# Two-layer hybrid recurrent and attention block with gated feed-forward layers

A Trainium2 kernel in raw Bass, and a series of changes to it. Each change is traced through the code, then its result is given.

The kernel keeps 256 tokens feature-major in `xT` and runs a recurrent layer (mLSTM, gated linear recurrence, S5) and then an attention layer, each followed by a feed-forward part. The sync engine streams weight units through the four slots of `ring`, the tensor engine multiplies them into PSUM banks, and the scalar and vector engines empty the banks; `landed`, `consumed` and `drained`, one semaphore per slot, order these steps. In `down()` the tensor engine runs eight rounds that fill banks 4 and 5 in turn from four units each, and the vector engine adds each bank into one tile of `xT` and raises `down_drained[b]`. A norm passes from the scalar engine's squares through `norm_squared` to the tensor engine's sums, then through `norm_summed`, `norm_mean` and `norm_rooted` to the vector engine's scaling. The `Count` objects compute their thresholds from a base, a running count, a loop index and an amount per round.

## The inputs

The reference program's inputs, by name, type and shape:

~~~text
x: float32 [1, 256, 2048]
mix_norm: float32 [1, 2048]
w_in: float32 [1, 2048, 12040]
s5_lam_re: float32 [1, 32, 64]
s5_lam_im: float32 [1, 32, 64]
s5_log_dt: float32 [1, 32]
s5_b_re: float32 [1, 32, 64, 16]
s5_b_im: float32 [1, 32, 64, 16]
s5_c_re: float32 [1, 32, 16, 64]
s5_c_im: float32 [1, 32, 16, 64]
s5_d: float32 [1, 512]
s5_w_glu: float32 [1, 512, 512]
s5_b_glu: float32 [1, 512]
hg_lower_bounds: float32 [1, 768]
hg_norm: float32 [1, 768]
ml_conv_w: float32 [1, 4, 768]
ml_conv_b: float32 [1, 768]
ml_w_qk: float32 [1, 4, 192, 384]
ml_b_ig: float32 [1, 4]
ml_b_fg: float32 [1, 4]
ml_norm: float32 [1, 768]
w_branch: float32 [1, 2048, 2048]
w_out: float32 [1, 2048, 2048]
ffn_norm: float32 [1, 2048]
ffn_w_up: float32 [1, 2048, 11264]
ffn_conv_w: float32 [1, 3, 11264]
ffn_conv_b: float32 [1, 11264]
ffn_w_down: float32 [1, 5632, 2048]
final_norm: float32 [2048]
g_mix_2: float32 [1, 2048]
w_in_2: float32 [1, 2048, 8256]
b_gate_2: float32 [1, 4096]
g_cq_2: float32 [1, 512]
w_uq_2: float32 [1, 512, 1536]
g_ckv_2: float32 [1, 512]
w_ukv_2: float32 [1, 512, 2048]
g_q_nope_2: float32 [1, 128]
g_q_rope_2: float32 [1, 64]
g_k_nope_2: float32 [1, 128]
g_k_rope_2: float32 [1, 64]
g_q_dil_2: float32 [1, 128]
g_k_dil_2: float32 [1, 128]
w_o_mla_2: float32 [1, 1024, 2048]
w_o_dil_2: float32 [1, 1024, 2048]
w_o_2: float32 [1, 2048, 2048]
g_ffn_2: float32 [1, 2048]
w_gate_up_2: float32 [1, 2048, 11264]
w_down_2: float32 [1, 5632, 2048]
~~~

## The kernel

This version passes the check below. Parts that the changes do not touch are left out, as marked.

~~~python
from contextlib import ExitStack
import numpy as np
import concourse.bass as bass
from concourse import mybir
F32 = mybir.dt.float32
I32 = mybir.dt.int32
ALU = mybir.AluOpType
ACT = mybir.ActivationFunctionType
AX = mybir.AxisListType
P = 128
T = 256
TB = T // P
D = 2048
KT = D // P
EPS = 1e-6
RING = 4
UNIT = KT * P
S5_TILES = 4
S5_STATES = 16
S5_STEPS = 8
HG = 6
ML = 4
ML_DH = 192
ML_TILES = 6
FF = 5632
FF_TILES = FF // P
DOWN = FF_TILES // 4
HEADS = 8
SLOPES = [2.0 ** -(h + 1) for h in range(HEADS)]
MASKED = -1e30
TWO_PI = 2 * np.pi
PI_HI, PI_MID = 6.28125, 0.0019350051879882812
PI_LO = TWO_PI - PI_HI - PI_MID
ROUND = 1.5 * 2 ** 23
PI_IN = 3.1415925
VEC = [("mix_norm", 16), ("final_norm", 16), ("ffn_norm", 16), ("g_mix", 16), ("g_ffn", 16),
# ... lines 37 to 44 left out
VCOLS = _n
U0, CX0, F0, O0, Q0, OG0 = 0, 4, 10, 16, 22, 28
M_TILES = 34
PIECES = []
# ... lines 49 to 52 left out
class Count:
    def __init__(self, sem):
        self.sem, self.base, self.i, self.per, self.k = sem, 0, None, 0, 0
    def add(self, n=1):
        self.k += n
    def value(self):
        if self.i is None or self.per == 0:
            return self.base + self.k
        return self.i * self.per + (self.base + self.k)
    def enter(self, i, per):
        self.base, self.k, self.i, self.per = self.base + self.k, 0, i, per
    def leave(self, rounds):
        assert self.k == self.per, (self.k, self.per)
        self.base, self.k, self.i, self.per = self.base + self.per * rounds, 0, None, 0
class Units:
    def __init__(self, landed, consumed, drained):
        self.pos = 0
        self.landed = [Count(s) for s in landed]
        self.consumed = [Count(s) for s in consumed]
        self.drained = [Count(s) for s in drained]
    def next(self, drained=True):
        s = self.pos % RING
        self.pos += 1
        self.landed[s].add(16)
        before, free = self.consumed[s].value(), self.drained[s].value()
        self.consumed[s].add()
        if drained:
            self.drained[s].add()
        return s, self.landed[s].value(), before, self.consumed[s].value(), free
    def enter(self, i, turns=1, drained=1):
        for c in self.landed:
            c.enter(i, 16 * turns)
        for c in self.consumed:
            c.enter(i, turns)
        for c in self.drained:
            c.enter(i, turns * drained)
    def leave(self, n):
        for c in self.landed + self.consumed + self.drained:
            c.leave(n)
    def skip(self, n, drained=True):
        for _ in range(n):
            self.next(drained)
    def all_drained(self):
        return [(c.sem, c.value()) for c in self.drained]
def build(nc, t, out):
    with ExitStack() as ctx:
        def sb(name, shape, dt=F32):
            return ctx.enter_context(nc.sbuf_tensor(name, shape, dt))
        ring = sb("ring", [P, RING, UNIT])
        xT = sb("xT", [P, KT, T])
        hT = sb("hT", [P, KT, T])
        vec = sb("vec", [P, VCOLS])
        cst = sb("cst", [P, 5, P])
        sel = sb("sel", [ML, ML, P])
        w_if = sb("w_if", [P, KT, 8])
        ones = sb("ones", [P, P])
        acol = sb("acol", [P, TB, ML])
        lb = sb("lb", [P, 4, HG])
        s5c = sb("s5c", [P, 16, S5_STATES])
        s5p = sb("s5p", [P, S5_STEPS, 3, S5_STATES])
        small = sb("small", [P, 2, 8])
        xms = sb("xms", [P, T])
        xrs = sb("xrs", [P, T])
        xtmp = sb("xtmp", [P, T])
        ARENA = nc.sbuf_bytes_remaining // 4 // 16 * 16
        arena = sb("arena", [P, ARENA])
        def tiles(at, n):
            assert at + n * T <= ARENA, (at + n * T, ARENA)
            return arena[:, at:at + n * T].rearrange("p (k t) -> p k t", t=T)
        MT = tiles(0, M_TILES)
        VN = arena[:, 34 * T:46 * T].rearrange("p (b h c) -> p b h c", b=TB, c=P)
        G = tiles(46 * T, 48)
        W = 94 * T
        CA, QH, KH = tiles(W, 6), tiles(W + 6 * T, 6), tiles(W + 12 * T, 6)
        rows = arena[0:ML, W + 18 * T:W + 24 * T].rearrange("p (k t) -> p k t", t=T)
        MB, TH = tiles(W + 24 * T, 4), tiles(W + 28 * T, 4)
        PM = arena[:, W:W + 6 * T].rearrange("p (h c) -> p h c", h=ML)
        HH, MSQ, MMS, MRS = CA, QH, KH[:, 0:4], MB
        HK, HPR, HX1 = tiles(W, 6), tiles(W + 6 * T, 6), tiles(W + 12 * T, 6)
        HX0, HF, HQ = MT[:, CX0:CX0 + 6], MT[:, F0:F0 + 6], MT[:, Q0:Q0 + 6]
        PD = tiles(W + 18 * T, 6)
        PO = arena[:, W + 24 * T:W + 27 * T].rearrange("p (h c) -> p h c", h=HG)
        HRS = tiles(W, 6)
        hmask = arena[:, W + 32 * T:W + 36 * T].bitcast(I32).rearrange("p (l c) -> p l c", l=8)
        HO, HSQ, HMS = HX1, HX0, HF
        SR = tiles(W, S5_STATES)
        SI = tiles(OG0 * T, S5_STATES)
        pads = arena[:, W + 16 * T:W + 22 * T].rearrange("p (n c) -> p n c", n=4)
        GA = tiles(W + 24 * T, 4)
        ACTS = tiles(0, FF_TILES)
        cv = tiles(46 * T, 8)
        P2 = tiles(0, 26)
        VD = arena[:, 26 * T:34 * T].rearrange("p (b h c) -> p b h c", b=TB, c=P)
        G2 = tiles(34 * T, 32)
        QN, QR, KN = tiles(66 * T, 8), tiles(74 * T, 4), tiles(78 * T, 8)
        VM = arena[:, 86 * T:94 * T].rearrange("p (b h c) -> p b h c", b=TB, c=P)
        SQ, MS, RS = tiles(94 * T, 8), tiles(102 * T, 8), tiles(110 * T, 8)
        band = tiles(118 * T, 6)
        CQ, CKV, KR = P2[:, 0:4], P2[:, 4:8], P2[:, 8:10]
        QD, KD = P2[:, 10:18], P2[:, 18:26]
        OA = P2[:, 0:8]
        ES = [SQ[:, 0:2], SQ[:, 2:4]]
        PS = [SQ[:, 4:6], SQ[:, 6:8]]
        BS = [MS[:, 0:2], MS[:, 2:4]]
        bank = [ctx.enter_context(nc.psum_tensor(f"bank{i}", [P, 2, T], F32)) for i in range(8)]
        bank_row = [b[:].rearrange("p a t -> p (a t)") for b in bank]
        def sem(name):
            return ctx.enter_context(nc.semaphore(name))
        landed = [sem(f"unit_landed{s}") for s in range(RING)]
        consumed = [sem(f"unit_consumed{s}") for s in range(RING)]
        drained = [sem(f"bank_drained{s}") for s in range(RING)]
        x_landed, vec_landed, cst_landed = sem("x_landed"), sem("vec_landed"), sem("cst_landed")
        hmask_landed, band_landed, x_stored = sem("hmask_landed"), sem("band_landed"), sem("x_stored")
        ones_set = sem("ones_set")
        dve_chain, act_chain = sem("dve_chain"), sem("act_chain")
        norm_squared, norm_summed = sem("norm_squared"), sem("norm_summed")
        norm_mean, norm_rooted, norm_done = sem("norm_mean"), sem("norm_rooted"), sem("norm_done")
        conv_ready, conv_act, qk_ready = sem("ml_conv_ready"), sem("ml_conv_act"), sem("ml_qk_ready")
        if_summed, rows_abs, rows_log, rows_ready, rows_thr = (sem("ml_if_summed"), sem("ml_rows_abs"),
                                                               sem("ml_rows_log"), sem("ml_rows_ready"),
                                                               sem("ml_rows_threshold"))
        cast_done, cast_taken = sem("ml_broadcast_done"), sem("ml_broadcast_taken")
        ml_scored, ml_arg, ml_exp, ml_p = sem("ml_scored"), sem("ml_arg"), sem("ml_exp"), sem("ml_p")
        ml_den, ml_rden, ml_num, ml_h = sem("ml_den"), sem("ml_rden"), sem("ml_num"), sem("ml_h")
        ml_done = sem("ml_done")
        hg_x, hg_scored, hg_taken, hg_out, hg_kept = (sem("hg_x"), sem("hg_scored"), sem("hg_taken"),
                                                      sem("hg_out"), sem("hg_kept"))
        hg_done = sem("hg_done")
        lb_arg, lb_exp = sem("hg_bound_arg"), sem("hg_bound_exp")
        s5_arg, s5_fn = sem("s5_arg"), sem("s5_function")
        s5_fed, s5_in, s5_states = sem("s5_fed"), sem("s5_input_kept"), sem("s5_states")
        s5_pre, s5_gelu = sem("s5_pre"), sem("s5_gelu")
        s5_gate, s5_done = sem("s5_gate"), sem("s5_done")
        silu_pair, ff_done = sem("silu_pair"), sem("ff_act_done")
        down_drained = [sem(f"down_drained{b}") for b in range(2)]
        at_scored, at_max, at_exp, at_p = sem("at_scored"), sem("at_max"), sem("at_exp"), sem("at_p")
        at_turned, at_pt, at_out, at_kept = sem("at_turned"), sem("at_pt"), sem("at_out"), sem("at_kept")
        at_bias, at_sum = sem("at_bias"), sem("at_biased")
        block = ctx.enter_context(nc.Block())
        def v(name, n=0, rows_=P):
            c = VAT[name] + n
            return vec[0:rows_, c:c + 1]
        def all_tiles(sq, n):
            return [[(ones[:], sq[:, k]) for k in range(n)]]
        def each_tile(sq, n):
            return [[(ones[:], sq[:, k])] for k in range(n)]
        blk32, ident, causal = cst[:, 0], cst[:, 1], cst[:, 2]
        NORMS = [
            dict(src=xT, sq=hT, ms=xms, rs=xrs, groups=all_tiles(hT, KT), n=D),
            dict(src=HH, sq=MSQ, ms=MMS, rs=MRS, n=ML_DH, groups=[
                [(cst[:, 3 + a // 64] if b - a < P else ones[:], MSQ[:, k]) for k, a, b, _ in PIECES[h]]
                for h in range(ML)]),
            dict(src=HO, sq=HSQ, ms=HMS, rs=HRS, groups=each_tile(HSQ, HG), n=P),
            dict(src=xT, sq=hT, ms=xms, rs=xrs, groups=all_tiles(hT, KT), n=D),
            dict(src=xT, sq=hT, ms=xms, rs=xrs, groups=all_tiles(hT, KT), n=D),
            dict(src=xT, sq=hT, ms=xms, rs=xrs, groups=all_tiles(hT, KT), n=D),
            dict(src=CQ, sq=SQ[:, 0:4], ms=MS[:, 0:1], rs=RS[:, 0:1], groups=all_tiles(SQ, 4), n=512),
            dict(src=CKV, sq=SQ[:, 0:4], ms=MS[:, 0:1], rs=RS[:, 0:1], groups=all_tiles(SQ, 4), n=512),
            dict(src=KR, sq=SQ[:, 0:2], ms=MS[:, 0:1], rs=RS[:, 0:1], n=64,
                 groups=[[(blk32, SQ[:, 0]), (blk32, SQ[:, 1])]]),
            dict(src=QD, sq=SQ, ms=MS, rs=RS, groups=each_tile(SQ, HEADS), n=P),
            dict(src=KD, sq=SQ, ms=MS, rs=RS, groups=each_tile(SQ, HEADS), n=P),
            dict(src=QN, sq=SQ, ms=MS, rs=RS, groups=each_tile(SQ, HEADS), n=P),
            dict(src=QR, sq=SQ[:, 0:4], ms=MS[:, 0:2], rs=RS[:, 0:2], n=64,
                 groups=[[(blk32, SQ[:, g]), (blk32, SQ[:, 2 + g])] for g in range(2)]),
            dict(src=KN, sq=SQ, ms=MS, rs=RS, groups=each_tile(SQ, HEADS), n=P),
            dict(src=xT, sq=hT, ms=xms, rs=xrs, groups=all_tiles(hT, KT), n=D),
        ]
        @block.sync
        def _(sp):
            units = Units(landed, consumed, drained)
            sp.dma_start(xT[:], t["xT"]).then_inc(x_landed, 16)
            sp.dma_start(vec[:], t["vec"]).then_inc(vec_landed, 16)
            def load(src, cols=UNIT):
                s, _, before, _, _ = units.next(False)
                if not isinstance(before, int) or before > 0:
                    sp.wait_ge(consumed[s], before)
                sp.dma_start(ring[:, s, 0:cols], src).then_inc(landed[s], 16)
            def stream(src, rounds, cols=UNIT):
                with sp.Fori(0, rounds) as i:
                    units.enter(i, drained=0)
                    for j in range(RING):
                        load(src[i * RING + j], cols)
                units.leave(rounds)
            w = t["w_mix"]
            for j in range(RING):
                load(w[j])
            sp.dma_start(cst[:], t["cst"]).then_inc(cst_landed, 16)
            sp.dma_start(sel[:], t["sel"]).then_inc(cst_landed, 16)
            sp.dma_start(w_if[:], t["w_if"]).then_inc(cst_landed, 16)
            sp.dma_start(hmask, t["hmask"]).then_inc(hmask_landed, 16)
            for j in range(RING, 10):
                load(w[j])
            stream(w[10:46], 9)
            for part in range(2):
                load(t["w_qk"][part], 8 * ML_DH)
            stream(t["w_gates"][0:24], 6)
            for part in range(2):
                load(t["s5_b"][part])
            stream(t["w_gates"][24:48], 6)
            for part in range(2):
                load(t["s5_c"][part])
            load(t["w_glu"][0])
            stream(t["w_branch"], 4)
            stream(t["w_out"], 4)
            stream(t["w_up"], 22)
            stream(t["w_down"], 16, DOWN * P)
            stream(t["w_in2"][0:24], 6)
            sp.wait_ge(norm_done, 6)
            sp.dma_start(band, t["band"]).then_inc(band_landed, 16)
            for j in (24, 25):
                load(t["w_in2"][j])
            stream(t["w_in2"][26:34], 2)
            for j in range(3):
                load(t["w_uq"][j])
            for j in range(4):
                load(t["w_ukv"][j])
            stream(t["w_in2"][34:66], 8)
            stream(t["w_mix2"], 4)
            stream(t["w_o2"], 4)
            stream(t["w_up2"], 22)
            stream(t["w_down2"], 16, DOWN * P)
            for b in range(2):
                sp.wait_ge(down_drained[b], 16)
            sp.dma_start(out, xT[:]).then_inc(x_stored, 16)
            sp.wait_ge(x_stored, 16)
        @block.tensor
        def _(pe):
            units = Units(landed, consumed, drained)
            down_free = [Count(s) for s in down_drained]
            norm = [0]
            def mm(o, lhsT, rhs, first=True, last=True):
                return nc.tensor.matmul(o, lhsT, rhs, start=first, stop=last)
            def take():
                s, there, _, _, _ = units.next(False)
                pe.wait_ge(landed[s], there)
                return s
            def unit(body):
                s, there, _, _, free = units.next()
                pe.wait_ge(landed[s], there)
                if not isinstance(free, int) or free > 0:
                    pe.wait_ge(drained[s], free)
                body(s).then_inc(consumed[s], 1)
            def rounds(n, body):
                with pe.Fori(0, n) as i:
                    units.enter(i)
                    for j in range(RING):
                        unit(body)
                units.leave(n)
            def project(s):
                for k in range(KT):
                    last = mm(bank[s][:, 0], ring[:, s, k * P:(k + 1) * P], hT[:, k], k == 0, k == KT - 1)
                return last
            def project_tokens(s):
                for b in range(TB):
                    for k in range(KT):
                        last = mm(bank[s][:, b, 0:P], hT[:, k, b * P:(b + 1) * P], ring[:, s, k * P:(k + 1) * P],
                                  k == 0, k == KT - 1)
                return last
            def drained_all():
                for s, n in units.all_drained():
                    pe.wait_ge(s, n)
            def sum_squares():
                n = NORMS[norm[0]]
                norm[0] += 1
                pe.wait_ge(norm_squared, norm[0])
                for g, parts in enumerate(n["groups"]):
                    for k, (one, sq) in enumerate(parts):
                        last = mm(bank[4 + g // 2][:, g % 2], one, sq, k == 0, k == len(parts) - 1)
                last.then_inc(norm_summed, 1)
            def banks_back():
                pe.wait_ge(norm_mean, norm[0])
            def down():
                with pe.Fori(0, 8) as i:
                    units.enter(i, turns=2, drained=0)
                    for c in down_free:
                        c.enter(i, 1)
                    for b in range(2):
                        pe.wait_ge(down_drained[b], down_free[b].value())
                        down_free[b].add()
                        for q in range(4):
                            s = take()
                            for k in range(DOWN):
                                last = mm(bank[4 + b][:, 0], ring[:, s, k * P:(k + 1) * P], ACTS[:, q * DOWN + k],
                                          q == 0 and k == 0, q == 3 and k == DOWN - 1)
                            last.then_inc(consumed[s], 1)
                units.leave(8)
                for c in down_free:
                    c.leave(8)
            pe.wait_ge(ones_set, 1)
# ... lines 343 to 349 left out
            for g in range(2):
                for k in range(KT):
                    last = mm(bank[7][0:ML, g], w_if[:, k, g * ML:(g + 1) * ML], hT[:, k], k == 0, k == KT - 1)
            last.then_inc(if_summed, 1)
            pe.wait_ge(conv_act, 1)
# ... lines 355 to 403 left out
            for lvl in range(9):
# ... lines 405 to 407 left out
                X = [HX0, HX1][lvl % 2]
# ... lines 409 to 456 left out
            Y = [MT[:, U0 + k] for k in range(4)] + [HQ[:, k] for k in range(6)] + [MT[:, O0 + k] for k in range(6)]
            def branches(s):
                for o, lo, hi in ((bank[s][:, 0], 0, 4), (bank[s][:, 1], 4, 10), (bank[4 + s][:, 0], 10, 16)):
                    for k in range(lo, hi):
                        last = mm(o, ring[:, s, k * P:(k + 1) * P], Y[k], k == lo, k == hi - 1)
                return last
# ... lines 463 to 468 left out
            rounds(22, project)
            pe.wait_ge(ff_done, FF_TILES)
            down()
            sum_squares()
# ... lines 473 to 483 left out
            def latent(src):
                def body(s):
                    for o in range(4):
                        for k in range(4):
                            c = (o * 4 + k) * P
                            last = mm(bank[s if o < 2 else 4 + s][:, o % 2], ring[:, s, c:c + P], src[:, k],
                                      k == 0, k == 3)
                    return last
                return body
            def latent_tokens(s):
                for b in range(TB):
                    for k in range(4):
                        last = mm(bank_row[s + 4 * b], CKV[:, k, b * P:(b + 1) * P],
                                  ring[:, s, k * 512:(k + 1) * 512], k == 0, k == 3)
                return last
# ... lines 499 to 546 left out
            def branches2(s):
                for half, y in enumerate((OA, QD)):
                    for k in range(HEADS):
                        c = (half * HEADS + k) * P
                        last = mm(bank[s][:, half], ring[:, s, c:c + P], y[:, k], k == 0, k == HEADS - 1)
                return last
# ... lines 553 to 562 left out
        def _(act):
# ... lines 564 to 566 left out
            A = nc.scalar.activation
            def link(ins):
                ins.then_inc(act_chain, 1)
                chain.add()
                act.wait_ge(act_chain, chain.value())
            def drain(body):
                s, _, _, there, _ = units.next()
                act.wait_ge(consumed[s], there)
                body(s).then_inc(drained[s], 1)
            def rounds(n, body):
                with act.Fori(0, n) as i:
                    units.enter(i)
                    for j in range(RING):
                        drain(lambda s: body(s, i * RING + j))
                units.leave(n)
            def skip(n, turns=1, kept=True):
                units.skip(n * RING * turns, kept)
            def square():
                n = NORMS[norm[0]]
                norm[0] += 1
                if norm[0] > 1:
                    act.wait_ge(norm_done, norm[0] - 1)
                A(n["sq"][:] if n["sq"] is hT else n["sq"], n["src"][:] if n["src"] is xT else n["src"],
                  ACT.Square).then_inc(norm_squared, 1)
            def root():
                n = NORMS[norm[0] - 1]
                act.wait_ge(norm_mean, norm[0])
                m, r = ((n[k][:] if n[k] in (xms, xrs) else n[k]) for k in ("ms", "rs"))
                A(r, m, ACT.Sqrt).then_inc(norm_rooted, 1)
            def drained_all():
                for s, n in units.all_drained():
                    act.wait_ge(s, n)
# ... lines 599 to 616 left out
            def gates(at, n):
                def body(s, m):
                    if isinstance(m, int):
                        return A(G[:, at + m], bank[s][:, 0], ACT.Sigmoid)
                    return A(G[:, bass.ds(m + at, 1)], bank[s][:, 0:1], ACT.Sigmoid)
                rounds(n, body)
# ... lines 623 to 654 left out
            gates(16, 1)
            act.wait_ge(hg_out, 1)
            for j in range(3):
                last = A(HO[:, 2 * j:2 * j + 2], bank[4 + j][:], ACT.Copy)
            link(last)
            square()
            gates(20, 1)
            root()
            units.next(False)
            _s, _, _, last_fed, _ = units.next(False)
            for n in range(S5_STATES):
                if n < S5_STATES - 1:
                    act.wait_ge(s5_fed, n + 1)
                else:
                    act.wait_ge(consumed[_s], last_fed)
                A(SR[:, n], bank[4 + n % 4][:, 0], ACT.Copy)
                A(SI[:, n], bank[4 + n % 4][:, 1], ACT.Copy).then_inc(s5_in, 1)
            gates(24, 6)
            units.next(False)
            units.next(False)
            act.wait_ge(s5_pre, 1)
            A(GA, GA, ACT.Gelu_apprx_tanh).then_inc(s5_gelu, 1)
            s, _, _, there, _ = units.next(False)
            act.wait_ge(consumed[s], there)
            for f in range(S5_TILES):
                last = A(MT[:, U0 + f], bank[4 + f // 2][:, f % 2], ACT.Sigmoid, bias=v("b_glu", f))
            last.then_inc(s5_gate, 1)
            skip(8)
            drained_all()
            square()
            root()
            with act.Fori(0, 22) as i:
                units.enter(i)
                for j in range(2):
                    s, _, _, _, free = units.next()
                    units.next()
                    act.wait_ge(drained[s], free + 1)
                    A(cv[:, 2 * j], cv[:, 2 * j], ACT.Silu).then_inc(silu_pair, 1)
            units.leave(22)
            skip(16, kept=False)
            for b in range(2):
                act.wait_ge(down_drained[b], 8)
            square()
            root()
            square()
            root()
            rounds(6, lambda s, n: A(P2[:, bass.ds(n, 1)], bank[s][:, 0:1], ACT.Copy))
            for j in (24, 25):
                drain(lambda s: A(P2[:, j], bank[s][:, 0], ACT.Copy))
            rounds(2, lambda s, n: A(VD[:, :, bass.ds(n, 1)].rearrange("p a b c -> p a (b c)"),
                                     bank[s][:, :, 0:P], ACT.Copy))
            drained_all()
            square()
            root()
            square()
            root()
            def two_banks(a, b):
                def body(s):
                    A(a, bank[s][:], ACT.Copy)
                    return A(b, bank[4 + s][:], ACT.Copy)
                return body
            def tokens(j):
                def body(s):
                    A(VM[:, 0, 4 * j:4 * j + 4].rearrange("p h c -> p (h c)"), bank_row[s], ACT.Copy)
                    return A(VM[:, 1, 4 * j:4 * j + 4].rearrange("p h c -> p (h c)"), bank_row[4 + s], ACT.Copy)
                return body
            for dst, j in ((QN, 0), (QN, 1), (QR, 0), (KN, 0), (KN, 1)):
                drain(two_banks(dst[:, 4 * j:4 * j + 2], dst[:, 4 * j + 2:4 * j + 4]))
            for j in range(2):
                drain(tokens(j))
            drained_all()
            def gates2(at, n):
                for j in range(RING * n):
                    drain(lambda s: A(G2[:, at + j], bank[s][:, 0], ACT.Sigmoid, bias=v("b_gate", at + j)))
            at = 0
            for j in range(6):
                square()
                root()
                if j in (0, 2, 4):
                    gates2(at, 1)
                    at += RING
            act.wait_ge(band_landed, 16)
            for h in range(2 * HEADS):
# ... lines 738 to 744 left out
                if h < HEADS:
                    for b in range(TB):
                        last = A(e[:, b], bank[4 + h % 2][:, b], ACT.Exp, bias=small[:, h % 2, 2 + b:3 + b],
                                 scale=192 ** -0.5, accum_out=small[:, h % 2, 4 + b:5 + b])
                else:
                    for b in range(TB):
                        last = A(e[:, b], e[:, b], ACT.Exp, bias=small[:, h % 2, 2 + b:3 + b])
                last.then_inc(at_exp, 1)
                if HEADS <= h < 2 * HEADS - 2:
# ... lines 754 to 777 left out
        def _(dve):
            V = nc.vector
# ... lines 780 to 782 left out
            M, ADD, SUB, MAX, MIN = ALU.mult, ALU.add, ALU.subtract, ALU.max, ALU.min
            def link(ins):
                ins.then_inc(dve_chain, 1)
                chain.add()
                dve.wait_ge(dve_chain, chain.value())
            def stt(o, a, s, b, op0=M, op1=M, **kw):
                return V.scalar_tensor_tensor(out=o, in0=a, scalar=s, in1=b, op0=op0, op1=op1, **kw)
            def tt(o, a, b, op=M):
                return V.tensor_tensor(o, a, b, op)
            def reciprocal_root():
                n = NORMS[norm[0]]
                norm[0] += 1
                dve.wait_ge(norm_summed, norm[0])
                G_ = len(n["groups"])
                one = n["ms"] is xms
                ms, rs = (n["ms"][:], n["rs"][:]) if one else (n["ms"], n["rs"])
                if G_ == 1:
                    last = V.tensor_scalar(ms if one else ms[:, 0], bank[4][:, 0], 1.0 / n["n"], EPS, M, ADD)
                else:
                    for j in range(G_ // 2):
                        last = V.tensor_scalar(ms[:, 2 * j:2 * j + 2], bank[4 + j][:], 1.0 / n["n"], EPS, M, ADD)
                last.then_inc(norm_mean, 1)
                dve.wait_ge(norm_rooted, norm[0])
                tmp = xtmp[:] if one else n["sq"][:, 0:G_]
                link(V.reciprocal(rs, rs))
                link(tt(tmp, ms, rs))
                link(tt(tmp, tmp, rs))
                link(V.tensor_scalar(tmp, tmp, -0.5, 1.5, M, ADD))
                link(tt(rs, rs, tmp))
                return rs
            def normalise(dst, src, gain):
                rs = reciprocal_root()
                for k in range(KT):
                    last = stt(dst[:, k], src[:, k], v(gain, k), rs)
                last.then_inc(norm_done, 1)
            def drained_all():
                for s, n in units.all_drained():
                    dve.wait_ge(s, n)
            def skip(n, kept=True):
                units.skip(n * RING, kept)
            V.memset(ones[:], 1.0).then_inc(ones_set, 1)
            dve.wait_ge(vec_landed, 16)
            dve.wait_ge(x_landed, 16)
            rs = reciprocal_root()
            for k in range(KT):
                last = stt(hT[:, k], xT[:, k], v("mix_norm", k), rs)
            last.then_inc(norm_done, 1)
            c = VAT["lam_re"]
            lr, li = vec[:, c:c + S5_STATES], vec[:, c + S5_STATES:c + 2 * S5_STATES]
            dt_, e_, th, kk, r1, kc, r2, mag, sn, cs, den, cr, ci, nci, t1, am1 = (s5c[:, j] for j in range(16))
            dve.wait_ge(s5_fn, 1)
            link(tt(e_, lr, dt_))
            link(tt(th, li, dt_))
            def reduced(o, k, shift):
                link(V.tensor_scalar(k, th, 1.0 / TWO_PI, shift / TWO_PI, M, ADD))
                link(V.tensor_scalar(k, k, ROUND, None, ADD))
                link(V.tensor_scalar(k, k, ROUND, None, SUB))
                link(stt(o, k, -PI_HI, th, M, ADD))
                link(stt(o, k, -PI_MID, o, M, ADD))
                link(stt(o, k, -PI_LO, o, M, ADD))
                link(V.tensor_scalar(o, o, shift, PI_IN, ADD, MIN))
                return V.tensor_scalar(o, o, -PI_IN, None, MAX)
            reduced(r1, kk, 0.0)
            reduced(r2, kc, float(np.pi / 2)).then_inc(s5_arg, 1)
            c = VAT["hg_lb"]
            tt(lb[:, 0], vec[:, c:c + HG], vec[:, c:c + HG], SUB).then_inc(lb_arg, 1)
            dve.wait_ge(lb_exp, 1)
            link(V.reciprocal(lb[:, 2], lb[:, 1]))
            link(tt(lb[:, 2], lb[:, 2], lb[:, 1]))
            link(tt(lb[:, 0], lb[:, 2], lb[:, 2], SUB))
            link(V.tensor_scalar(lb[:, 1], lb[:, 0], -1.0, 1.0, M, ADD))
            dve.wait_ge(s5_fn, 2)
            zr, zi, nzi = s5p[:, 0, 0], s5p[:, 0, 1], s5p[:, 0, 2]
            link(tt(zr, mag, cs))
            link(tt(zi, mag, sn))
            link(V.tensor_scalar(nzi, zi, -1.0, None, M))
            for k in range(1, S5_STEPS):
                a, b = s5p[:, k - 1], s5p[:, k]
                link(tt(t1, a[:, 1], a[:, 1]))
                link(tt(b[:, 0], a[:, 0], a[:, 0]))
                link(tt(b[:, 0], b[:, 0], t1, SUB))
                link(stt(b[:, 1], a[:, 0], 2.0, a[:, 1]))
                link(V.tensor_scalar(b[:, 2], b[:, 1], -1.0, None, M))
# ... lines 866 to 949 left out
            def halves(ap, B):
                return ap.rearrange("p k t -> p (k t)").rearrange("p (n two b) -> p n two b", two=2, b=B)
            def meet(lvl):
                B = 1 << (lvl - 1)
                X = [HX0, HX1][lvl % 2]
                if lvl >= 3:
                    dve.wait_ge(hg_scored, lvl - 1)
                x, q, k, pf, pr = (halves(a, B) for a in (X, HQ, HK, HF, HPR))
                tt(x[:, :, 1], q[:, :, 1], pf[:, :, 1])
                tt(x[:, :, 0], k[:, :, 0], pr[:, :, 0]).then_inc(hg_x, 1)
                if B < P:
                    n = [P, HG * T // (2 * B), B]
                    link(tt(pr[:, :, 0], pr[:, :, 0], pf[:, :, 1, B - 1:B].broadcast_to(n)))
                    link(tt(pf[:, :, 1], pf[:, :, 1], pf[:, :, 0, B - 1:B].broadcast_to(n)))
# ... lines 964 to 990 left out
                def coef(ap):
                    return ap[:, bass.ds(i, 1)]
                def state(ap):
                    return ap[:, bass.ds(i, 1)].rearrange("p k t -> p (k t)")
# ... lines 995 to 1026 left out
            def rounds(n, body):
                with dve.Fori(0, n) as i:
                    units.enter(i)
                    for j in range(RING):
                        s, _, _, there, _ = units.next()
                        dve.wait_ge(consumed[s], there)
                        body(s, i * RING + j).then_inc(drained[s], 1)
                units.leave(n)
            def looped(n, per, body):
                with dve.Fori(0, n) as i:
                    units.enter(i)
                    chain.enter(i, per)
                    body(i)
                units.leave(n)
                chain.leave(n)
# ... lines 1042 to 1060 left out
                return body
            def add_residual(s, n):
                return tt(xT[:, bass.ds(n, 1)], xT[:, bass.ds(n, 1)], bank[s][:, 0:1], ADD)
            def down():
                with dve.Fori(0, 8) as i:
                    units.enter(i, turns=2, drained=0)
                    for b in range(2):
                        for q in range(4):
                            s, _, _, there, _ = units.next(False)
                        dve.wait_ge(consumed[s], there)
                        n = i * 2 + b
                        tt(xT[:, bass.ds(n, 1)], xT[:, bass.ds(n, 1)], bank[4 + b][:, 0:1], ADD)\
                            .then_inc(down_drained[b], 1)
                units.leave(8)
            looped(4, 4 * 4, gated([(G, 0, 0, 0), (G, 16, 0, 1), (G, 32, 4, 0)]))
            rounds(4, add_residual)
            drained_all()
            normalise(hT, xT, "ffn_norm")
            pairs = Count(silu_pair)
            def conv_pairs(i):
                pairs.enter(i, 2)
                for j in range(2):
                    for half in range(2):
                        s, _, _, there, free = units.next()
                        dve.wait_ge(consumed[s], there)
                        n = i * RING + (2 * j + half)
                        o, x = cv[:, 2 * j + half], bank[s][:, 0]
                        def w(c):
                            return vec[:, bass.ds(n * 4 + (VAT["ffn_conv"] + c), 1)]
                        link(V.tensor_scalar(o, x, w(2), w(3), M, ADD))
                        link(stt(o[:, 1:], x[:, 0:T - 1], w(1), o[:, 1:], M, ADD))
                        stt(o[:, 2:], x[:, 0:T - 2], w(0), o[:, 2:], M, ADD).then_inc(drained[s], 1)
                    dve.wait_ge(drained[s], free + 1)
                    pairs.add()
                    dve.wait_ge(silu_pair, pairs.value())
                    tt(ACTS[:, bass.ds(i * 2 + j, 1)], cv[:, 2 * j:2 * j + 1], cv[:, 2 * j + 1:2 * j + 2])\
                        .then_inc(ff_done, 1)
            looped(22, 8, conv_pairs)
            pairs.leave(22)
            down()
            for b in range(2):
                dve.wait_ge(down_drained[b], 8)
            normalise(xT, xT, "final_norm")
            dve.wait_ge(norm_done, 5)
            normalise(hT, xT, "g_mix")
            skip(6)
            units.skip(2)
            skip(2)
            drained_all()
            for src, gain in ((CQ, "g_cq"), (CKV, "g_ckv")):
                rs = reciprocal_root()
                for k in range(4):
                    last = stt(src[:, k], src[:, k], v(gain, k), rs[:, 0])
                last.then_inc(norm_done, 1)
            units.skip(7)
            drained_all()
            cos, sin = band[:, 4:5], band[:, 5:6]
            def rope(x1, x2, n):
                c, s = cos.broadcast_to([P, n, T]), sin.broadcast_to([P, n, T])
                a, b, c2 = MS[:, 0:n], MS[:, 2:2 + n], MS[:, 4:4 + n]
                link(tt(a, x1, c))
                link(tt(b, x2, s))
                link(tt(c2, x1, s))
                link(tt(x1, a, b, SUB))
                link(tt(b, x2, c))
                tt(x2, c2, b, ADD).then_inc(norm_done, 1)
            def heads(x, gain):
                rs = reciprocal_root()
                n = x.shape[1]
                link(tt(x, x, rs))
                V.tensor_scalar(x, x, v(gain), None, M).then_inc(norm_done, 1)
            rs = reciprocal_root()
            for half in range(2):
                last = stt(KR[:, half], KR[:, half], v("g_k_rope", half), rs[:, 0])
            link(last)
            dve.wait_ge(band_landed, 16)
            rope(KR[:, 0:1], KR[:, 1:2], 1)
            heads(QD, "g_q_dil")
            heads(KD, "g_k_dil")
            skip(1)
            heads(QN, "g_q_nope")
            rs = reciprocal_root()
            for half in range(2):
# ... lines 1144 to 1151 left out
            for h in range(2 * HEADS):
                e, m = ES[h % 2], small[:, h % 2]
                s = bank[4 + h % 2]
                dve.wait_ge(at_scored, h + 1)
# ... lines 1156 to 1189 left out
_OUT = (P, KT, T)
def kernel(**inputs):
    import concourse.bacc as _bacc
    from concourse.bass_utils import run_bass_kernel_spmd as _run
    arrays = host_layout({k: np.asarray(a) for k, a in inputs.items()})
    nc = _bacc.Bacc("TRN2", target_bir_lowering=False, num_devices=1)
    t = {k: nc.dram_tensor("in_" + k, a.shape, mybir.dt.from_np(a.dtype), kind="ExternalInput").ap()
         for k, a in arrays.items()}
    out = nc.dram_tensor("out", _OUT, F32, kind="ExternalOutput").ap()
    build(nc, t, out)
    r = _run(nc, [{"in_" + k: a for k, a in arrays.items()}], core_ids=[0])
    y = np.asarray(r.results[0]["out"])
    return np.ascontiguousarray(y.transpose(2, 1, 0)).reshape(1, T, D)
def unit_tiles(w, group=1):
    K, N = w.shape
    a = w.reshape(K // P, P, N // P, P).transpose(2, 1, 0, 3).reshape(N // P // group, group, P, K)
    return np.ascontiguousarray(a.transpose(0, 2, 1, 3)).reshape(N // P // group, P, group * K)
def down_tiles(w):
    a = w.reshape(4, DOWN, P, KT, P).transpose(3, 0, 2, 1, 4)
    return np.ascontiguousarray(a).reshape(4 * KT, P, DOWN * P)
def columns(x):
    return x.reshape(-1, P).T
def host_layout(g):
# ... lines 1213 to 1217 left out
    a["w_gates"] = unit_tiles(w[:, at[10]:])
    a["w_if"] = np.ascontiguousarray(w[:, at[8]:at[10]].reshape(KT, P, 8).transpose(1, 0, 2))
    qk = np.zeros((2, P, ML, 2, ML_DH), np.float32)
    for h in range(ML):
# ... lines 1222 to 1255 left out
    def put(name, cols, rows=P):
        vec[0:rows, VAT[name]:VAT[name] + cols.shape[1]] = cols
# ... lines 1258 to 1276 left out
    for name in ("g_q_rope", "g_k_rope"):
        put(name, np.tile(g[name + "_2"][0].reshape(2, 32).T, (4, 1)))
# ... lines 1279 to 1283 left out
    a["vec"] = vec
    a["xT"] = np.ascontiguousarray(g["x"][0].T.reshape(KT, P, T).transpose(1, 0, 2))
    i = np.arange(P)
    cst = np.zeros((P, 5, P), np.float32)
# ... lines 1288 to 1296 left out
    for lvl in range(1, 8):
        B = 1 << (lvl - 1)
# ... lines 1299 to 1310 left out
    band[:, 4] = np.tile(np.cos(ang), (4, 1))
    band[:, 5] = np.tile(np.sin(ang), (4, 1))
# ... lines 1313 to 1315 left out
~~~

## The check

Each version is built for the chip and then run in the instruction-level simulator with its race detector on. The run must end, and the outputs must be finite and agree with the reference within bounds. A version can fail by a data race (a PSUM bank conflict among them), a semaphore race, a deadlock, NaN or inf, wrong values, a read of memory that it has not written, or a refusal by the build. The simulator fills memory that was never written with NaN and refuses most reads of bytes that still belong to an earlier tile.

## Change 1, to the kernel above

~~~diff
--- before.py
+++ after.py
@@ -280,6 +280,8 @@
         def _(pe):
             units = Units(landed, consumed, drained)
             down_free = [Count(s) for s in down_drained]
+            for c in down_free:
+                c.base = 1
             norm = [0]
             def mm(o, lhsT, rhs, first=True, last=True):
                 return nc.tensor.matmul(o, lhsT, rhs, start=first, stop=last)
~~~

The tensor engine's `down_free` counters, which supply the thresholds for its waits on `down_drained` in `down()`, now start with a base of 1 instead of 0. Two things are to be checked: whether each `down_drained[b]` can reach the first threshold in `down()` before the matmuls behind that wait have run, and whether the base carried through `enter` and `leave` matches the increments made by the second `down()`.

In the tensor engine's `down()`, `c.enter(i, 1)` makes `value()` equal to `i` plus the base, so round 0 now asks for 1 on `down_drained[0]`. The increment is `.then_inc(down_drained[b], 1)` on the vector engine's residual add, which follows `dve.wait_ge(consumed[s], there)` for the fourth unit of the group. The sync engine loads 221 units before `w_down`, so the group occupies slots 1, 2, 3 and 0, and that wait is on `consumed[0]`. The matmul that raises it closes q = 3 and stands behind the tensor engine's own wait. With `down_drained[0]` at 0, the tensor engine waits for the add and the add waits for the matmul: a deadlock.

`c.leave(8)` turns base 1 into 9, so round i of the second `down()` asks for 9 + i. The adds made before that round number 8 + i. The threshold is one too high there as well, but round 0 of the first pass has already stopped the tensor engine.

Verdict: it deadlocks.

Result: the version deadlocked.

~~~text
DeadlockException: Deadlock detected!
simulate(): machine quiescent with 5 timeline(s) still parked — deadlock:
  Core 0: PE waits for DVE, DVE waits for PE.
  The program has branches, so an instruction said to be still to come may never run.
  Core 0: PE is stuck at I-7387 (FusedRegOps, just before kernel.py:287): down_drained0 (Sem164) is 0 and must be >= 1. DVE I-6536 (TensorTensor, kernel.py:793) would add 1, but comes 1 instruction after I-7495, where DVE is stuck; 1 more instruction would add to it.
  Core 0: DVE is stuck at I-7495 (FusedRegOps, just before kernel.py:793): unit_consumed0 (Sem104) is 56 and must be >= 57. PE I-2480 (Matmult, kernel.py:287) would add 1, but comes 45 instructions after I-7387, where PE is stuck; 18 more instructions would add to it.
[cut]
~~~

## Change 2, to the kernel above

~~~diff
--- before.py
+++ after.py
@@ -273,13 +273,15 @@
             stream(t["w_up2"], 22)
             stream(t["w_down2"], 16, DOWN * P)
             for b in range(2):
-                sp.wait_ge(down_drained[b], 16)
+                sp.wait_ge(down_drained[b], 1 + 2 * KT // 2)
             sp.dma_start(out, xT[:]).then_inc(x_stored, 16)
             sp.wait_ge(x_stored, 16)
         @block.tensor
         def _(pe):
             units = Units(landed, consumed, drained)
             down_free = [Count(s) for s in down_drained]
+            for c in down_free:
+                c.base = 1
             norm = [0]
             def mm(o, lhsT, rhs, first=True, last=True):
                 return nc.tensor.matmul(o, lhsT, rhs, start=first, stop=last)
@@ -693,7 +695,7 @@
             units.leave(22)
             skip(16, kept=False)
             for b in range(2):
-                act.wait_ge(down_drained[b], 8)
+                act.wait_ge(down_drained[b], 1 + KT // 2)
             square()
             root()
             square()
@@ -821,6 +823,8 @@
             def skip(n, kept=True):
                 units.skip(n * RING, kept)
             V.memset(ones[:], 1.0).then_inc(ones_set, 1)
+            for b in range(2):
+                V.memset(small[:, b], 0.0).then_inc(down_drained[b], 1)
             dve.wait_ge(vec_landed, 16)
             dve.wait_ge(x_landed, 16)
             rs = reciprocal_root()
~~~

The vector engine clears `small` and increments each `down_drained[b]` at its start, `down_free` begins at 1, and the sync and scalar engines' `down_drained` waits rise by one. Two things are to be checked: whether every threshold on `down_drained` agrees with the extra increment in both passes, and whether the vector engine's unchanged wait for 8 still leaves `xT` complete before `normalise` reads it.

Both memsets of `small` stand ahead of `dve.wait_ge(vec_landed, 16)` and bring each `down_drained[b]` to 1. Round i of the tensor engine's first `down()` asks for 1 + i, which the memset and the adds of rounds 0 to i - 1 supply, so from round 1 on bank `4 + b` is rewritten only after the add of the round before has read it. `c.leave(8)` gives base 9, and the second pass asks for 9 + i against 1 + 8 + i. With `KT` 16, the scalar engine's `1 + KT // 2` is 9, memset plus 8 adds, and the sync engine's `1 + 2 * KT // 2` is 17, memset plus 16. Every raised threshold matches its count.

The vector engine's wait for 8 is met by the memset and seven adds, which leaves the adds into tiles 14 and 15 of `xT` uncovered. `normalise` first calls `reciprocal_root`, which waits for `norm_summed`. The tensor engine raises that after `norm_squared`, which the scalar engine's Square raises after its waits for 9 on both semaphores. So `xT` is complete before `normalise` reads it.

Verdict: it passes the check.

Result: the version passed the check.

## Change 3, on top of change 2

~~~diff
--- before.py
+++ after.py
@@ -1103,7 +1103,7 @@
             pairs.leave(22)
             down()
             for b in range(2):
-                dve.wait_ge(down_drained[b], 8)
+                dve.wait_ge(down_drained[b], 1 + KT // 2)
             normalise(xT, xT, "final_norm")
             dve.wait_ge(norm_done, 5)
             normalise(hT, xT, "g_mix")
~~~

The vector engine's wait on each `down_drained[b]` after the first `down()`, ahead of the `final_norm` call to `normalise`, goes from 8 to `1 + KT // 2`. Two things are to be checked: whether the early `small` memsets and the first `down()` together bring each `down_drained[b]` to that value, and whether the wait covers the last residual adds into `xT` before `normalise` reads it.

In the version it starts from, `V.memset(small[:, b], 0.0)` adds 1 to each `down_drained[b]`, and the vector engine's `down()` runs `dve.Fori(0, 8)` with one add per bank, which adds 8. `KT` is 2048 / 128 = 16, so `1 + KT // 2` is 9. The vector engine issues all nine increments ahead of this wait. The matmuls behind its adds are released by thresholds 1 + i, met by the memset and i earlier adds, so every round completes. The wait for 9 is met.

The adds write tile `i * 2 + b`, and round 7 writes tiles 14 and 15. A count of 9 needs the memset and all eight adds, and the second `down()` comes later in the vector engine's program, so no other add can fill it. "VectorE: DVE Perf Modes" in the Trainium skill says that the drain between two instructions does not make a read after a write on this engine safe, and that a semaphore between them does. Here the loop over `b` waits on both semaphores, so both final adds have completed before `normalise` reads `xT`.

Verdict: it passes the check.

Result: the version passed the check.
